# A change to a kernel

A Trainium2 kernel in Tile for eight cores. Each change is traced through the code before it is run; then its result is given, and at the end why.

## The inputs

From the reference program:

~~~python
D_MODEL = 1024
BATCH = 1
SEQ = 1024
DEPTH = 1
SSD_D_INNER = 1024
SSD_HEAD_DIM = 64
SSD_HEADS = SSD_D_INNER // SSD_HEAD_DIM
SSD_GROUPS = 2
SSD_D_STATE = 128
SSD_CONV = 4
SSD_CHUNK = 128
SSD_CONV_DIM = SSD_D_INNER + 2 * SSD_GROUPS * SSD_D_STATE
SSD_NORM_EPS = 1e-5
DA_HEADS = 8
DA_HEAD_DIM = 64
DA_WIDTH = DA_HEADS * 2 * DA_HEAD_DIM
ROPE_THETA = 500000.0
ROPE_DIM = DA_HEAD_DIM // 4
Q_BLOCK = 128
SUBLN_EPS = 1e-5
D_FF = 2816
FFN_CONV = 3
N_BRANCH = 2
NORM_EPS = 1e-6
IN_SPLITS = (
    SSD_D_INNER,
    SSD_D_INNER + SSD_CONV_DIM,
    SSD_D_INNER + SSD_CONV_DIM + SSD_HEADS,
    SSD_D_INNER + SSD_CONV_DIM + SSD_HEADS + DA_WIDTH,
    SSD_D_INNER + SSD_CONV_DIM + SSD_HEADS + 2 * DA_WIDTH,
    SSD_D_INNER + SSD_CONV_DIM + SSD_HEADS + 3 * DA_WIDTH,
)
IN_WIDTH = SSD_D_INNER + SSD_CONV_DIM + SSD_HEADS + 3 * DA_WIDTH + N_BRANCH * D_MODEL
kernel_name = 'hybrid_ssd_diffattn_gated_convffn'
~~~

The reference program's inputs, by name, type and shape, before any split over the cores:

~~~text
x: bfloat16 [1, 1024, 1024]
c: bfloat16 [1, 1024]
w_ada: bfloat16 [1, 1024, 6144]
b_ada: bfloat16 [1, 6144]
pre_norm1_w: bfloat16 [1, 1024]
w_in: bfloat16 [1, 1024, 7696]
conv_ssd_w: bfloat16 [1, 4, 1536]
conv_ssd_b: bfloat16 [1, 1536]
dt_bias: bfloat16 [1, 16]
a_log: bfloat16 [1, 16]
d_skip: bfloat16 [1, 16]
ssd_norm_w: bfloat16 [1, 1024]
w_ssd_o: bfloat16 [1, 1024, 1024]
lambda_q1: bfloat16 [1, 64]
lambda_k1: bfloat16 [1, 64]
lambda_q2: bfloat16 [1, 64]
lambda_k2: bfloat16 [1, 64]
subln_w: bfloat16 [1, 128]
w_attn_o: bfloat16 [1, 1024, 1024]
w_out: bfloat16 [1, 1024, 1024]
post_norm1_w: bfloat16 [1, 1024]
pre_norm2_w: bfloat16 [1, 1024]
w_up: bfloat16 [1, 1024, 5632]
conv_ffn_w: bfloat16 [1, 3, 5632]
conv_ffn_b: bfloat16 [1, 5632]
w_down: bfloat16 [1, 2816, 1024]
post_norm2_w: bfloat16 [1, 1024]
~~~

## The kernel

This version passes the check below. Parts that the changes do not touch are left out, as marked.

~~~python
import numpy as np
import ml_dtypes
import concourse.bass as bass
import concourse.tile as tile
from concourse import mybir
AF = mybir.ActivationFunctionType
ALU = mybir.AluOpType
BF = mybir.dt.bfloat16
F32 = mybir.dt.float32
AX = mybir.AxisListType.X
ALL = [list(range(8))]
NEG = -1.0e30
def input_shard_spec():
    return {}
def _const_bf():
    p = np.arange(128)
    ident = np.eye(128)
    u = (p[:, None] <= p[None, :]).astype(np.float32)
    sl = (p[:, None] > p[None, :]).astype(np.float32)
    mq = np.where(p[None, :] > p[:, None], NEG, 0.0)
    mk = np.where(p[:, None] > p[None, :], NEG, 0.0)
    ones = np.ones((128, 128))
    return np.concatenate([ident, u, sl, mq, mk, ones], axis=1).astype(ml_dtypes.bfloat16)
# ... lines 24 to 38 left out
def kernel(tc, ins, outs):
    nc = tc.nc
    V, S, G, T, Y = nc.vector, nc.scalar, nc.gpsimd, nc.tensor, nc.sync
    out = outs[0]
    pid = nc.partition_id()
    def dep(inst, on):
        tc.add_manual_dep(
            inst.ins, on.ins.name,
            mybir.DependencyInfo(mybir.DependencyClass.Sync, mybir.DependencyReason.DATA),
            reason="stream")
    chain = []
    def stream(out_ap, in_ap, depth=3):
        i = Y.dma_start(out=out_ap, in_=in_ap)
        if len(chain) >= depth:
            dep(i, chain[-depth])
        chain.append(i)
        return i
    with tc.sbuf_pool(name="c", bufs=1) as cp, tc.sbuf_pool(name="w", bufs=1) as wp, \
            tc.sbuf_pool(name="t", bufs=2) as tp, tc.psum_pool(name="ps", bufs=3) as pp:
        def ps(shape, dt=F32, name="ps"):
            return pp.tile(shape, dt, tag="ps", name=name, bufs=3)
        def ps2(name="S"):
            return pp.tile([128, 1024], F32, tag="S", name=name, bufs=2)
        TAGS = {"qb": ("pT", 4), "qr": ("pT", 4), "b512": ("pT", 4), "jk5": ("jk", 2)}
        def tt(shape, dt, name, bufs=2):
            tag, bufs = TAGS.get(name, (name, bufs))
            return tp.tile(shape, dt, tag=tag, name=name, bufs=bufs)
        R2 = 54 * 1024
        PR = R2
        P2 = PR + 32 * 1024
        HR = P2 + 40 * 1024
        def at(shape, dt, name, off):
            return wp.tile(shape, dt, name=name, offset=off)
# ... lines 72 to 81 left out
        wout = at([128, 8, 1024], BF, "wout", 36 * 1024)
        slots = [4096 * i for i in range(9)] + [P2 + 4096 * i for i in range(10)] + [PR + 4096 * i for i in range(8)]
        slots += [36 * 1024 + 4096 * i for i in range(4)] + [0, 4096]
        wup = [at([128, 8, 256], BF, f"wup{i}", slots[i]) for i in range(22)]
        wdn = [at([128, 2, 1024], BF, f"wdn{i}", slots[22 + i]) for i in range(11)]
        og = at([128, 8, 1024], BF, "og", 16384)
        hTo = at([128, 8, 131], BF, "hTo", 43072)
        dgx = [at([128, 128], BF, f"dg{i}", 45184 + 256 * i) for i in range(7)] + [cp.tile([128, 128], BF, name="dg7")]
        gsend = at([128, 8, 2, 128], BF, "gsend", HR + 16448)
        fT = at([128, 22, 128], BF, "fT", HR + 16448)
        xr = at([128, 1027], BF, "xr", P2)
        xc = at([128, 1024], F32, "xc", P2 + 2080)
        xth = at([128, 1024], BF, "xth", P2 + 6176)
        bsend = at([128, 8, 3, 128], BF, "bsend", P2 + 8224)
        bcx = at([128, 4, 128], F32, "bcx", P2 + 14368)
        dec = at([128, 2, 8, 128], BF, "dec", P2)
        cbm = at([128, 8, 128], BF, "cbm", P2 + 4096)
        pvb = at([128, 8, 128], BF, "pvb", P2 + 6144)
        laU = at([128, 8, 2, 128], BF, "laU", P2 + 8224)
        xdt = at([128, 16, 64], BF, "xdt", P2 + 8192)
        xde = at([128, 16, 64], BF, "xde", P2 + 10240)
        eaT = at([128, 1024], BF, "eaT", P2 + 14336)
        B0 = P2 + 16416
        kT = at([128, 1024], BF, "kT", B0)
        qT = at([128, 1024], BF, "qT", B0 + 2048)
        cq = at([128, 2048], BF, "cq", B0 + 4096)
        va = at([128, 8, 128], BF, "va", B0 + 8192)
        brecv = at([128, 8, 3, 128], BF, "brecv", B0 + 10272)
        sz = at([128, 1024], BF, "sz", B0 + 16416)
        xsT = at([128, 1024], BF, "xsT", B0 + 18464)
        ysend = at([128, 8, 128], BF, "ysend", B0 + 20512)
        hT = at([128, 8, 1027], BF, "hT", HR)
        x1 = at([128, 1024], F32, "x1", HR)
        yn = at([128, 8, 128], BF, "yn", HR + 4096)
        ms_ = at([128, 8, 128], BF, "ms_", HR + 6144)
        mT = at([128, 8, 128], BF, "mT", HR + 8192)
        x1b = at([128, 1024], BF, "x1b", HR + 10240)
        hT2 = at([128, 8, 130], BF, "hT2", HR + 12288)
        x2 = at([128, 1024], BF, "x2", HR + 14368)
        w_ada = ins["w_ada"][0]
        w_in = ins["w_in"][0]
        w_up = ins["w_up"][0]
        xd_ = ins["x"][0]
        def kp(ap):
            return ap.rearrange("(k p) n -> p k n", p=128)
        def r128(v):
            return v.rearrange("(k p) -> k p", p=128)
        t1 = cp.tile([106, 128], BF, name="t1")
        S.dma_start(out=t1[0:8, :], in_=r128(ins["c"][0]))
        xo = cp.tile([128, 1024], BF, name="xo")
        stream(xo[:], xd_[bass.ds(pid * 128, 128), :])
        cb = cp.tile([128, 768], BF, name="cb")
        S.dma_start(out=cb[:], in_=nc.inline_tensor(_const_bf(), name="cbf")[:, :])
        IDN, U, SL, MQ, MK, ONE = [cb[:, 128 * i:128 * i + 128] for i in range(6)]
        S.dma_start(out=t1[16:24, :], in_=r128(ins["pre_norm2_w"][0]))
        S.dma_start(out=t1[8:16, :], in_=r128(ins["pre_norm1_w"][0]))
        S.dma_start(out=t1[24:72, :], in_=r128(ins["b_ada"][0]))
        stream(ada1[:], kp(w_ada[:, bass.ds(pid * 256, 256)]))
        for i in range(8):
# ... lines 141 to 143 left out
        pq_ = cp.tile([128, 128], BF, name="pq_")
# ... lines 145 to 155 left out
        def ld(w, n, depth=2):
            for q in range(4):
                stream(w[:, 2 * q:2 * q + 2, :], kp(ins[n][0][256 * q:256 * q + 256, :]), depth)
        def ld_up(i, depth=2):
            o = 256 * (i // 2) + 2816 * (i % 2)
            stream(wup[i][:], kp(w_up[:, o:o + 256]), depth)
        def ld_dn(i):
            stream(wdn[i][:], kp(ins["w_down"][0][256 * i:256 * i + 256, :]))
        ld(wso, "w_ssd_o")
        ld(wao, "w_attn_o")
        nhalf = cp.tile([128, 8], F32, name="nhalf")
        V.memset(nhalf[:], -0.5)
        def rsqrt(dst, src, scale, eps, name):
            n = src.shape[-1]
            tmp = tt([128, n], F32, "rs" + name)
            V.tensor_scalar(tmp[:], src, scale, eps, ALU.mult, ALU.add)
            G.tensor_tensor(dst, tmp[:], nhalf[:, 0:n], ALU.pow)
        pc = ps([128, 8], BF)
        T.transpose(pc[:], t1[0:8, :], IDN[0:8, 0:8])
        ct = cp.tile([128, 8], F32, name="ct")
        V.tensor_copy(ct[:], pc[:])
        cth = cp.tile([128, 8], F32, name="cth")
        S.activation(cth[:], ct[:], AF.Tanh, scale=0.5)
        csl = cp.tile([128, 8], BF, name="csl")
        V.scalar_tensor_tensor(csl[:], cth[:], 1.0, ct[:], ALU.add, ALU.mult)
        def modvec(wt, nb, name, extra=None):
            nt = nb + (extra is not None)
            ms = cp.tile([128, nt], F32, name="ms" + name)
# ... lines 184 to 190 left out
            mg = cp.tile([128, 8, nt], F32, name="mg" + name)
# ... lines 192 to 195 left out
        def own_scale(dst):
            ssx = cp.tile([128, 1], F32, name="ssx")
            jk = tt([128, 1024], BF, "jk")
            S.activation(jk[:], xo[:], AF.Square, accum_out=ssx[:])
            rsqrt(dst, ssx[:], 1.0 / 1024, 1e-6, "x")
# ... lines 201 to 203 left out
        PT0 = cp.tile([128, 72], F32, name="PT0")
        V.tensor_copy(PT0[:], pt0[:])
        wu = ps([128, 512])
        for _ in range(12):
            T.matmul(wu[:], lhsT=IDN, rhs=cb[:, 0:512], start=True, stop=True)
        V.memset(hT[:, :, 0:3], 0.0)
        sh1 = cp.tile([128, 8], F32, name="sh1")
        A1 = cp.tile([128, 8], F32, name="A1")
        for j in range(4):
            first_dg = V.tensor_scalar(dgx[j][:], IDN, m1[:, j, 2:3], None, ALU.mult)
        V.tensor_tensor(sh1[:].rearrange("p (r j) -> p r j", j=2), m1[:, 0:4, 0:2], PT0[:, 24:32].rearrange("p (r j) -> p r j", j=2), ALU.add)
        V.tensor_tensor(A1[:].rearrange("p (r j) -> p r j", j=2), m1[:, 4:8, 0:2], PT0[:, 32:40].rearrange("p (r j) -> p r j", j=2), ALU.add)
        V.scalar_tensor_tensor(A1[:], A1[:], 1.0, PT0[:, 8:16], ALU.add, ALU.mult)
        for j in range(4, 8):
            V.tensor_scalar(dgx[j][:], IDN, m1[:, j, 2:3], None, ALU.mult)
        for g in range(2):
            for k in range(8):
                if k % 4 == 0:
                    big = ps2()
                px = big[:, 512 * (k % 2):512 * (k % 2) + 512] if k % 4 < 2 else ps([128, 512])
                for i in range(4):
                    T.matmul(px[:, 128 * i:128 * i + 128], lhsT=xt[4 * g + i][:, 128 * k:128 * k + 128], rhs=dgx[4 * g + i][:], start=True, stop=True)
                dst = hT[:, k, 3 + 512 * g:3 + 512 * g + 512]
                if k % 2 == 0:
                    S.activation(dst, px[:, 0:512], AF.Identity, bias=sh1[:, k:k + 1], scale=A1[:, k:k + 1])
                else:
                    V.tensor_scalar(dst, px[:, 0:512], A1[:, k:k + 1], sh1[:, k:k + 1], ALU.mult, ALU.add)
        def rows(dst, src):
            dep(G.dma_start(out=dst, in_=src), first_dg)
        rows(t1[72:76, :], r128(ins["conv_ssd_b"][0, 1024:1536]))
        for j in range(4):
            rows(t1[76 + 4 * j:80 + 4 * j, :], r128(ins["conv_ssd_w"][0, j, 1024:1536]))
        rows(t1[92:93, :], ins["conv_ssd_b"][:, bass.ds(pid * 128, 128)])
        rows(t1[93:97, :], ins["conv_ssd_w"][0, :, bass.ds(pid * 128, 128)])
        rows(t1[97:105, :], r128(ins["ssd_norm_w"][0]))
        rows(t1[105:106, :], ins["subln_w"][:, :])
        lamv = cp.tile([128, 4, 64], BF, name="lamv")
        for j, n in enumerate(("lambda_q1", "lambda_k1", "lambda_q2", "lambda_k2")):
            rows(lamv[:, j, :], ins[n][0, :].partition_broadcast(128))
        dtv = cp.tile([128, 2, 2], BF, name="dtv")
        rows(dtv[:, 0, :], ins["dt_bias"][0, bass.ds(pid * 2, 2)].partition_broadcast(128))
        rows(dtv[:, 1, :], ins["a_log"][0, bass.ds(pid * 2, 2)].partition_broadcast(128))
        dsk = cp.tile([128, 1], BF, name="dsk")
        for h in range(2):
            rows(dsk[64 * h:64 * h + 64, :], ins["d_skip"][0, bass.ds(pid * 2 + h, 1)].partition_broadcast(64))
        pn_w = cp.tile([16, 128], BF, name="pn_w")
        rows(pn_w[0:8, :], r128(ins["post_norm1_w"][0]))
        rows(pn_w[8:16, :], r128(ins["post_norm2_w"][0]))
        t2 = cp.tile([88, 128], BF, name="t2")
        t3 = cp.tile([88, 128], BF, name="t3")
        for j in range(2):
            rows(t2[44 * j:44 * j + 44, :], r128(ins["conv_ffn_w"][0, j]))
        rows(t3[0:44, :], r128(ins["conv_ffn_w"][0, 2]))
        rows(t3[44:88, :], r128(ins["conv_ffn_b"][0]))
        pt = ps([128, 106], BF)
        T.transpose(pt[:], t1[:], IDN[0:106, 0:106])
        PT1 = cp.tile([128, 106], F32, name="PT1")
        V.tensor_copy(PT1[:], pt[:])
        hw = cp.tile([128, 25], F32, name="hw")
        V.tensor_scalar(hw[:], PT1[:, 72:97], 0.5, None, ALU.mult)
        def qk_proj(j, g):
            p_ = ps2()
            for k in range(8):
                T.matmul(p_[:, 0:512], lhsT=wqkv[:, k, 128 * j:128 * j + 128], rhs=hT[:, k, 3 + 512 * g:515 + 512 * g], start=k == 0, stop=k == 7)
            qb = tt([128, 512], BF, "qb")
            S.activation(qb[:], p_[:, 0:512], AF.Copy, scale=0.125 if j == 0 else 1.0)
            return qb
        def qk_rot(j, g, qb):
            dst = (qT, kT)[j]
            sl_ = slice(512 * g, 512 * g + 512)
            p2_ = ps([128, 512])
            T.matmul(p2_[:], lhsT=pq_[:], rhs=qb[:], start=True, stop=True)
            qr = tt([128, 512], BF, "qr")
            V.tensor_tensor(qr[:], p2_[:], cq[:, 1024 + 512 * g:1536 + 512 * g], ALU.mult)
            V.tensor_tensor(dst[:, sl_], qb[:], cq[:, sl_], ALU.mult)
            V.tensor_tensor(dst[:, sl_], dst[:, sl_], qr[:], ALU.add)
        dtr = cp.tile([128, 8, 2], F32, name="dtr")
        def v_tiles(i0, n):
            p_ = ps([128, 3, 130])
            for i in range(n):
                for k in range(8):
                    t0 = 3 + 128 * (i0 + i)
                    T.matmul(p_[:, i, :], lhsT=hT[:, k, t0:t0 + 128], rhs=wqkv[:, k, 256:386], start=k == 0, stop=k == 7)
            S.copy(va[:, i0:i0 + n, :], p_[:, 0:n, 0:128])
            V.tensor_copy(dtr[:, i0:i0 + n, :], p_[:, 0:n, 128:130])
        V.memset(xr[:, 0:3], 0.0)
        def xs_half(g):
            px = ps([128, 512])
            for k in range(8):
                T.matmul(px[:], lhsT=wxs[:, k, :], rhs=hT[:, k, 3 + 512 * g:515 + 512 * g], start=k == 0, stop=k == 7)
            S.copy(xr[:, 3 + 512 * g:515 + 512 * g], px[:])
            S.activation(xc[:, 512 * g:512 * g + 512], px[:], AF.Identity, bias=hw[:, 20:21], scale=hw[:, 24:25])
        def a2a(dst, src):
            with tc.collective(replica_groups=ALL, shared_outs=[dst], sems=1) as cc:
                inc = cc.remote_dma_broadcast_einops(dst, src, remote_sem=cc.sems[0], rearrange="R p S f -> S p R f")
                cc.wait_inc(cc.sems[0], inc, acquire=[dst])
        q0 = qk_proj(0, 0)
        k0 = qk_proj(1, 0)
        qk_rot(0, 0, q0)
        q1 = qk_proj(0, 1)
        qk_rot(1, 0, k0)
# ... lines 305 to 307 left out
        qk_rot(1, 1, k1)
        bct = cp.tile([128, 4, 128], BF, name="bct")
        bcs = cp.tile([128, 4, 128], BF, name="bcs")
        def bc_proj(b2):
            pb = ps([128, 2, 131])
            for j in range(2):
                b = 2 * b2 + j
                for k in range(8):
                    T.matmul(pb[:, j, :], lhsT=wbc[:, k, 128 * b:128 * b + 128], rhs=hTo[:, k, :], start=k == 0, stop=k == 7)
            for j in range(2):
                b = 2 * b2 + j
                S.activation(bcx[:, b, :], pb[:, j, 3:131], AF.Identity, bias=hw[:, b:b + 1], scale=hw[:, 16 + b:17 + b])
            for tap in range(3):
                for j in range(2):
                    b = 2 * b2 + j
                    V.scalar_tensor_tensor(bcx[:, b, :], pb[:, j, tap:tap + 128], hw[:, 4 + 4 * tap + b:5 + 4 * tap + b], bcx[:, b, :], ALU.mult, ALU.add)
        def bc_send():
            S.activation(bct[:], bcx[:], AF.Tanh)
            V.scalar_tensor_tensor(bcs[:].rearrange("p a b -> p (a b)"), bct[:].rearrange("p a b -> p (a b)"), 1.0, bcx[:].rearrange("p a b -> p (a b)"), ALU.add, ALU.mult)
            for g in range(2):
                for j in range(2):
                    V.tensor_copy(bsend[:, 4 * g:4 * g + 4, j, :], bcs[:, g + 2 * j, :].unsqueeze(1).to_broadcast([128, 4, 128]))
        def bc_send2():
            pbt = ps([128, 2, 128], BF)
            for g in range(2):
                T.transpose(pbt[:, g, :], bcs[:, g, :], IDN)
            for g in range(2):
                S.copy(bsend[:, 4 * g:4 * g + 4, 2, :], pbt[:, g, :].unsqueeze(1).to_broadcast([128, 4, 128]))
            a2a(brecv[:].rearrange("p r a b -> p r (a b)"), bsend[:].rearrange("p r a b -> p r (a b)"))
        lj = cp.tile([128, 64], F32, name="lj")
        ls = cp.tile([128, 2], F32, name="ls")
        for j in range(2):
            V.scalar_tensor_tensor(lj[:], lamv[:, 2 * j, :], 1.0, lamv[:, 2 * j + 1, :], ALU.mult, ALU.mult, accum_out=ls[:, j:j + 1])
        le = cp.tile([128, 2], F32, name="le")
        S.activation(le[:], ls[:], AF.Exp)
        lamc = cp.tile([128, 2], F32, name="lamc")
        V.memset(lamc[:, 0:1], 1.0)
        V.scalar_tensor_tensor(lamc[:, 1:2], le[:, 1:2], -0.2, le[:, 0:1], ALU.add, ALU.subtract)
        av = cp.tile([128, 2], F32, name="av")
        S.activation(av[:], dtv[:, 1, :], AF.Exp)
        sub8 = cp.tile([128, 1], F32, name="sub8")
        V.tensor_scalar(sub8[:], PT1[:, 105:106], 0.8, None, ALU.mult)
        asend = cp.tile([128, 8, 128], BF, name="asend")
        att = {}
        def a1(i):
            cols = 128 * (i + 1)
            pS = [ps2(), ps2()]
            for lo in range(0, cols, 512):
                hi = min(cols, lo + 512)
                for s in range(2):
                    T.matmul(pS[s][:, lo:hi], lhsT=qT[64 * s:64 * s + 64, 128 * i:128 * i + 128], rhs=kT[64 * s:64 * s + 64, lo:hi], start=True, stop=hi != cols)
            for s in range(2):
                T.matmul(pS[s][:, cols - 128:cols], lhsT=IDN, rhs=MQ, start=False, stop=True)
            nm = tt([128, 2], F32, "nm")
            att["S", i] = (pS, nm)
        def a2max(i, s):
            pS, nm = att["S", i]
            V.reduce_max(nm[:, s:s + 1], pS[s][:, 0:128 * (i + 1)], axis=AX, negate=True)
        def a2exp(i):
            pS, nm = att["S", i]
            cols = 128 * (i + 1)
            sm = tt([128, 2], F32, "sm")
            pr = [tt([128, 1024], BF, "P", 4) for _ in range(2)]
            for s in range(2):
                S.activation(pr[s][:, 0:cols], pS[s][:, 0:cols], AF.Exp, bias=nm[:, s:s + 1], accum_out=sm[:, s:s + 1])
            att["P", i] = (pr, sm)
        def a3(i):
            pr, sm = att["P", i]
            rc = tt([128, 2], F32, "rc")
            V.reciprocal(rc[:], sm[:])
            V.tensor_tensor(rc[:], rc[:], lamc[:], ALU.mult)
            dg = tt([128, 2, 128], BF, "dga")
            for s in range(2):
                V.tensor_scalar(dg[:, s, :], IDN, rc[:, s:s + 1], None, ALU.mult)
            att["P", i] = (pr, dg)
        def c1(i):
            pr, dg = att["P", i]
            pbs = []
            for b0 in range(0, i + 1, 4):
                nb = min(4, i + 1 - b0)
                pt_ = ps([128, 4, 128])
                for j in range(b0, b0 + nb):
                    for s in range(2):
                        T.matmul(pt_[:, j - b0, :], lhsT=pr[s][:, 128 * j:128 * j + 128], rhs=dg[:, s, :], start=s == 0, stop=s == 1)
                pb_ = tt([128, 4, 128], BF, "pT", 4)
                S.copy(pb_[:, 0:nb, :], pt_[:, 0:nb, :])
                pbs.append((b0, nb, pb_))
            att["T", i] = pbs
        def c2(i):
            if i % 4 == 3:
                att["o"] = pp.tile([128, 4, 128], F32, tag="o", name="po", bufs=1)
            po = att["o"]
            for b0, nb, pb_ in att["T", i]:
                for j in range(b0, b0 + nb):
                    T.matmul(po[:, i % 4, :], lhsT=pb_[:, j - b0, :], rhs=va[:, j, :], start=j == 0, stop=j == i)
            oq = tt([128, 128], BF, "oq")
            so = tt([128, 1], F32, "so")
            S.activation(oq[:], po[:, i % 4, :], AF.Square, accum_out=so[:])
            att["O", i] = (po, so)
        def c3(i):
            po, so = att["O", i]
            ro = tt([128, 1], F32, "ro")
            rsqrt(ro[:], so[:], 1.0 / 128, 1e-5, "o")
            att["R", i] = ro
        def c4(i):
            obb = tt([128, 128], BF, "obb")
            V.tensor_scalar(obb[:], att["O", i][0][:, i % 4, :], att["R", i][:], None, ALU.mult)
            att["B", i] = obb
        def d1(i):
            pt2 = ps([128, 128], BF)
            T.transpose(pt2[:], att["B", i][:], IDN)
            S.activation(asend[:, i, :], pt2[:], AF.Copy, scale=sub8[:])
        dt = cp.tile([128, 8, 2], F32, name="dt")
        la = cp.tile([128, 8, 2], F32, name="la")
        de = cp.tile([128, 2, 8, 2], F32, name="de")
        pv = [cp.tile([128, 128], F32, name=f"pv{j}") for j in range(3)]
        dD = cp.tile([128, 128], BF, name="dD")
        dskf = cp.tile([128, 1], F32, name="dskf")
        yrecv = cp.tile([128, 8, 128], BF, name="yrecv")
        grecv = cp.tile([128, 8, 2, 128], BF, name="grecv")
        GB = cp.tile([128, 2, 1024], BF, name="GB")
        CF = cp.tile([128, 4, 44], F32, name="CF")
        A2 = cp.tile([128, 8], F32, name="A2")
        mod2 = cp.tile([128, 32], F32, name="mod2")
        sh2 = mod2[:, 8:16]
        def f_dt1():
            dtb = dtv[:, 0, :].unsqueeze(1).to_broadcast([128, 8, 2])
            V.tensor_tensor(dt[:], dtr[:], dtb, ALU.add)
            S.activation(dt[:], dt[:], AF.Softplus)
        def f_conv():
            for tap in range(3):
                V.scalar_tensor_tensor(xc[:], xr[:, tap:tap + 1024], hw[:, 21 + tap:22 + tap], xc[:], ALU.mult, ALU.add)
        lab = cp.tile([128, 8, 2], BF, name="lab")
        def f_dt2():
            V.scalar_tensor_tensor(la[:], dt[:], -1.0, av[:].unsqueeze(1).to_broadcast([128, 8, 2]), ALU.mult, ALU.mult)
            V.tensor_copy(lab[:], la[:])
            V.tensor_tensor(laU[:], U.unsqueeze(1).unsqueeze(1).to_broadcast([128, 8, 2, 128]), lab[:].unsqueeze(3).to_broadcast([128, 8, 2, 128]), ALU.mult)
        def f_pd():
            pd = ps([128, 32])
            labf = lab[:].rearrange("p c h -> p (c h)")
            T.matmul(pd[:, 0:16], lhsT=SL, rhs=labf, start=True, stop=True)
            T.matmul(pd[:, 16:32], lhsT=ONE, rhs=labf, start=True, stop=True)
            S.activation(de[:].rearrange("p a c h -> p (a c h)"), pd[:], AF.Exp)
        def f_xs2():
            S.activation(xth[:], xc[:], AF.Tanh)
            V.scalar_tensor_tensor(xsT[:], xth[:], 1.0, xc[:], ALU.add, ALU.mult)
            V.tensor_copy(dskf[:], dsk[:])
            V.tensor_scalar(dD[:], IDN, dskf[:], None, ALU.mult)
        def f_z(g):
            pz = ps([128, 512])
            for k in range(8):
                T.matmul(pz[:], lhsT=wz[:, k, :], rhs=hT[:, k, 3 + 512 * g:515 + 512 * g], start=k == 0, stop=k == 7)
            zt = tt([128, 512], F32, "f512", 3)
            S.activation(zt[:], pz[:], AF.Tanh, scale=0.5)
            V.scalar_tensor_tensor(sz[:, 512 * g:512 * g + 512], zt[:], 1.0, pz[:], ALU.add, ALU.mult)
        def f_ea():
            for g in range(2):
                pe = ps([128, 4, 128])
                for h in range(2):
                    T.matmul(pe[64 * h:64 * h + 64, :, :], lhsT=ONE[:, 0:64], rhs=laU[:, 4 * g:4 * g + 4, h, :], start=True, stop=True)
                S.activation(eaT[:, 512 * g:512 * g + 512].rearrange("p (c t) -> p c t", c=4), pe[:], AF.Exp)
        def f_dec(h):
            for g in range(2):
                pe = ps([128, 4, 128])
                T.matmul(pe[:], lhsT=SL, rhs=laU[:, 4 * g:4 * g + 4, h, :], start=True, stop=True)
                S.activation(dec[:, h, 4 * g:4 * g + 4, :], pe[:], AF.Exp)
        def f_xt():
            pxt = ps([128, 8, 128], BF)
            for c in range(8):
                T.transpose(pxt[:, c, :], xsT[:, 128 * c:128 * c + 128], IDN)
            V.tensor_tensor(xdt[:], pxt[:].rearrange("p c (h d) -> p (c h) d", h=2), dt[:].rearrange("p c h -> p (c h)").unsqueeze(2).to_broadcast([128, 16, 64]), ALU.mult)
            V.tensor_tensor(xde[:], xdt[:], de[:, 0].rearrange("p c h -> p (c h)").unsqueeze(2).to_broadcast([128, 16, 64]), ALU.mult)
        def f_cb():
            for g in range(2):
                pcb = ps([128, 4, 128])
                for c in range(4):
                    T.matmul(pcb[:, c, :], lhsT=brecv[:, 4 * g + c, 0, :], rhs=brecv[:, 4 * g + c, 1, :], start=True, stop=True)
                V.tensor_tensor(cbm[:, 4 * g:4 * g + 4, :], pcb[:], U.unsqueeze(1).to_broadcast([128, 4, 128]), ALU.mult)
        def f_wt():
            for h in range(2):
                V.tensor_tensor(dec[:, h], cbm[:], dec[:, h], ALU.mult)
        def f_state():
            V.memset(pvb[:, 0, :], 0.0)
            for g in range(2):
                pst = ps([128, 4, 128])
                for c in range(4):
                    cc_ = 4 * g + c
                    if cc_ == 7:
                        continue
                    T.matmul(pst[:, c, :], lhsT=brecv[:, cc_, 2, :], rhs=xde[:, 2 * cc_:2 * cc_ + 2, :].rearrange("p h d -> p (h d)"), start=True, stop=True)
                for c in range(4):
                    cc_ = 4 * g + c
# ... lines 500 to 507 left out
                    G.tensor_copy(pvb[:, cc_ + 1, :], new[:])
        def f_y(g):
            p1 = ps([128, 512])
            p2 = ps([128, 512])
            T.matmul(p1[:], lhsT=dD[:], rhs=xsT[:, 512 * g:512 * g + 512], start=True, stop=False)
            for c in range(4):
                cc_ = 4 * g + c
                for h in range(2):
                    T.matmul(p1[64 * h:64 * h + 64, 128 * c:128 * c + 128], lhsT=xdt[:, 2 * cc_ + h, :], rhs=dec[:, h, cc_, :], start=False, stop=c == 3)
                T.matmul(p2[:, 128 * c:128 * c + 128], lhsT=pvb[:, cc_, :], rhs=brecv[:, cc_, 1, :], start=True, stop=True)
            ya = tt([128, 512], F32, "f512", 3)
            V.tensor_tensor(ya[:], p2[:], eaT[:, 512 * g:512 * g + 512], ALU.mult)
            V.tensor_tensor(ya[:], ya[:], p1[:], ALU.add)
            V.scalar_tensor_tensor(ysend[:, 4 * g:4 * g + 4, :].rearrange("p a b -> p (a b)"), ya[:], 0.5, sz[:, 512 * g:512 * g + 512], ALU.mult, ALU.mult)
            if g == 1:
                a2a(yrecv[:], ysend[:])
        def f_gate(a, g):
            pg = ps([128, 512])
            for k in range(8):
                T.matmul(pg[:], lhsT=wg[:, k, 128 * a:128 * a + 128], rhs=hT[:, k, 3 + 512 * g:515 + 512 * g], start=k == 0, stop=k == 7)
            S.activation(gsend[:, 4 * g:4 * g + 4, a, :], pg[:].rearrange("p (r t) -> p r t", r=4), AF.Tanh, scale=0.5)
            if a == 1 and g == 1:
                a2a(grecv[:].rearrange("p r a t -> p r (a t)"), gsend[:].rearrange("p r a t -> p r (a t)"))
        def f_gb():
# ... lines 532 to 536 left out
            g12 = cp.tile([128, 16], BF, name="g12")
# ... lines 538 to 541 left out
            gr = cp.tile([16, 128], BF, name="gr")
            V.tensor_copy(gr[:], pgr[:])
            for a in range(2):
                for hf in range(2):
                    pgb = ps([128, 512])
                    for c in range(4):
                        j = 8 * a + 4 * hf + c
                        T.matmul(pgb[:, 128 * c:128 * c + 128], lhsT=IDN[0:16, j:j + 1].to_broadcast([16, 128]), rhs=gr[:], start=True, stop=True)
                    S.copy(GB[:, a, 512 * hf:512 * hf + 512], pgb[:])
            for j, t_ in enumerate((t2, t3)):
                pcf = ps([128, 88], BF)
                T.transpose(pcf[:], t_[:], IDN[0:88, 0:88])
                V.tensor_copy(CF[:, 2 * j:2 * j + 2, :].rearrange("p a b -> p (a b)"), pcf[:])
        def f_yn():
# ... lines 556 to 565 left out
            for g in range(2):
                V.tensor_scalar(dgy[:, g, :], IDN, yrs[:, g:g + 1], None, ALU.mult)
                T.matmul(py[:, g, :], lhsT=ONE, rhs=dgy[:, g, :], start=True, stop=True)
            for r in range(8):
                V.scalar_tensor_tensor(yn[:, r, :], yrecv[:, r, :], PT1[:, 97 + r:98 + r], py[:, r // 4, :], ALU.mult, ALU.mult)
        def f_so(hf):
            pz = ps([128, 4, 128])
            for c in range(4):
                for r in range(8):
                    T.matmul(pz[:, c, :], lhsT=wso[:, r, 512 * hf + 128 * c:512 * hf + 128 * c + 128], rhs=yn[:, r, :], start=r == 0, stop=r == 7)
            V.tensor_tensor(ms_[:, 4 * hf:4 * hf + 4, :], pz[:], grecv[:, 4 * hf:4 * hf + 4, 0, :], ALU.mult)
        def f_early():
            for i in range(9, 13):
                ld_up(i)
        def f_wout():
            ld(wout, "w_out")
        def f_mod2():
            att["m2"] = modvec(ada2, 4, "2")
            for i in range(9):
                ld_up(i)
        order = list(range(7, -1, -1))
        hto = lambda: V.tensor_copy(hTo[:], hT[:, :, bass.ds(pid * 128, 131)])
        f1 = [[lambda: v_tiles(3, 3), lambda: v_tiles(6, 2), hto],
              [lambda: bc_proj(0), lambda: bc_proj(1), f_dt1],
              [lambda: xs_half(1), f_conv],
              [lambda: f_gate(0, 1), f_xs2],
              [lambda: f_gate(1, 0), f_pd],
              [lambda: f_gate(1, 1), f_cb],
              [lambda: f_z(0), f_wout],
              [lambda: f_y(0)]]
        f2 = [[lambda: xs_half(0)],
              [bc_send, f_mod2, bc_send2],
              [lambda: f_gate(0, 0), f_dt2],
              [f_ea, lambda: f_dec(0)],
              [lambda: f_dec(1), f_xt],
              [f_state, f_wt],
              [lambda: f_z(1), f_gb],
              [lambda: f_y(1), f_early]]
        E_ = mybir.EngineType
        with tc.manual_schedule(engines={E_.PE, E_.Activation, E_.DVE}):
            for t_ in range(9):
                cur = order[t_] if t_ < 8 else None
                p1_ = order[t_ - 1] if t_ >= 1 else None
                p2_ = order[t_ - 2] if t_ >= 2 else None
                if cur is not None:
                    a1(cur)
                    a2max(cur, 0)
                    a2max(cur, 1)
                    a2exp(cur)
                if p2_ is not None:
                    c4(p2_)
                    d1(p2_)
                if cur is not None:
                    for f in f1[t_]:
                        f()
                if p1_ is not None:
                    c2(p1_)
                if cur is not None:
                    for f in f2[t_]:
                        f()
                if p1_ is not None:
                    c3(p1_)
                if cur is not None:
                    a3(cur)
                    c1(cur)
            c4(order[7])
            d1(order[7])
        arecv = cp.tile([128, 8, 128], BF, name="arecv")
        a2a(arecv[:], asend[:])
        V.tensor_scalar(grecv[:], grecv[:], 0.5, 0.5, ALU.mult, ALU.add)
        f_yn()
        f_so(0)
        f_so(1)
        pm = ps2()
        first = None
        for hf in range(2):
            p_a = ps([128, 4, 128])
            for c in range(4):
                for r in range(8):
                    i = T.matmul(p_a[:, c, :], lhsT=wao[:, r, 512 * hf + 128 * c:512 * hf + 128 * c + 128], rhs=arecv[:, r, :], start=r == 0, stop=r == 7)
                    first = first or i
            mb = tt([128, 4, 128], BF, "b512")
            gsl = slice(4 * hf, 4 * hf + 4)
            V.tensor_tensor(mb[:], p_a[:], grecv[:, gsl, 1, :], ALU.mult)
            V.tensor_tensor(mT[:, gsl, :], mb[:], ms_[:, gsl, :], ALU.add)
            for r in range(4 * hf, 4 * hf + 4):
                for h2 in range(2):
                    T.matmul(pm[:, 512 * h2:512 * h2 + 512], lhsT=mT[:, r, :], rhs=wout[:, r, 512 * h2:512 * h2 + 512], start=r == 0, stop=r == 7)
        for i in range(13, 19):
            ld_up(i, 3)
            if i == 13:
                dep(chain[-1], first)
        for i in range(19, 22):
            ld_up(i, 3)
        for i in range(9):
            ld_dn(i)
        def row_rsqrt(halves, name):
            st = tt([128, 2], F32, "st" + name)
            for hf in range(2):
                jk = tt([128, 512], BF, "jk5")
                S.activation(jk[:], halves[hf], AF.Square, accum_out=st[:, hf:hf + 1])
            sm = tt([128, 1], F32, "sm" + name)
            V.tensor_scalar(sm[:], st[:, 0:1], st[:, 1:2], 1024e-6, ALU.add, ALU.add)
            r = tt([128, 1], F32, "r" + name)
            G.tensor_tensor(r[:], sm[:], nhalf[:, 0:1], ALU.pow)
            return r
        rm = row_rsqrt([pm[:, 0:512], pm[:, 512:1024]], "m")
        xas = []
        for hf in range(2):
            xa = tt([128, 512], F32, "f512", 3)
            V.tensor_tensor(xa[:], pm[:, 512 * hf:512 * hf + 512], GB[:, 0, 512 * hf:512 * hf + 512], ALU.mult)
            xas.append(xa)
        for hf in range(2):
            sl_ = slice(512 * hf, 512 * hf + 512)
            V.scalar_tensor_tensor(x1b[:, sl_], xas[hf][:], rm[:], xo[:, sl_], ALU.mult, ALU.add)
        st2 = tt([128, 2], F32, "sth")
        for hf in range(2):
# ... lines 683 to 688 left out
        dg2 = cp.tile([128, 128], BF, name="dg2")
# ... lines 690 to 704 left out
        hs = cp.tile([128, 8, 2], BF, name="hs")
        V.tensor_copy(hs[:], hT2[:, :, 128:130])
        hal = cp.tile([128, 9, 16], BF, name="hal")
# ... lines 708 to 714 left out
        def up(b):
            pu = pus[b] = ps([128, 2, 130])
            for a in range(2):
                wt = wup[2 * (b // 2) + a]
                for k in range(8):
                    T.matmul(pu[:, a, 2:130], lhsT=wt[:, k, 128 * (b % 2):128 * (b % 2) + 128], rhs=hT2[:, k, 2:130], start=k == 0, stop=k == 7)
        def up_halo(b):
            pu = pus[b]
            for a in range(2):
                wt = wup[2 * (b // 2) + a]
                for k in range(8):
                    T.matmul(pu[:, a, 0:2], lhsT=wt[:, k, 128 * (b % 2):128 * (b % 2) + 128], rhs=hT2[:, k, 0:2], start=k == 0, stop=k == 7)
        def up_all(b):
            pu = pus[b] = ps([128, 2, 130])
            for a in range(2):
                wt = wup[2 * (b // 2) + a]
                for k in range(8):
                    T.matmul(pu[:, a, :], lhsT=wt[:, k, 128 * (b % 2):128 * (b % 2) + 128], rhs=hT2[:, k, :], start=k == 0, stop=k == 7)
        def conv(b):
            pu = pus[b]
            cv = tt([128, 2, 128], F32, "cv", 3)
            for a in range(2):
                n = 22 * a + b
                S.activation(cv[:, a, :], pu[:, a, 2:130], AF.Identity, bias=CF[:, 3, n:n + 1], scale=CF[:, 2, n:n + 1])
                V.scalar_tensor_tensor(cv[:, a, :], pu[:, a, 1:129], CF[:, 1, n:n + 1], cv[:, a, :], ALU.mult, ALU.add)
                V.scalar_tensor_tensor(cv[:, a, :], pu[:, a, 0:128], CF[:, 0, n:n + 1], cv[:, a, :], ALU.mult, ALU.add)
            ge = tt([128, 128], F32, "ge", 3)
            S.activation(ge[:], cv[:, 0, :], AF.Gelu_apprx_tanh)
            G.tensor_tensor(fT[:, b, :], ge[:], cv[:, 1, :], ALU.mult)
        def down(b):
            for hf in range(2):
                T.matmul(pdn[:, 512 * hf:512 * hf + 512], lhsT=fT[:, b, :], rhs=wdn[b // 2][:, b % 2, 512 * hf:512 * hf + 512], start=b == 0, stop=b == 21)
# ... lines 747 to 774 left out
~~~

## The check

Each version is built for the chip and then run in the instruction-level simulator with its race detector on. The run must end, and the outputs must be finite and agree with the reference within bounds. A version can fail by a data race, a semaphore race, a deadlock, NaN or inf, wrong values, a read of memory that it has not written, or a refusal by the build. The simulator fills memory that was never written with NaN and refuses most reads of bytes that still belong to an earlier tile. Tile gives a tile its slot at its first write; tiles of one tag take their slots in the order in which the code first writes them, while other ready work may be reordered; a deadlock over slots is found when the kernel is built. The race detector takes semaphore waits and drains, with what follows from them, as order. Queue order serves between TensorE's matmuls and transposes, except in the row-tile case below; on another engine it does not order a compute instruction's write after an earlier compute instruction's read, whatever the distance. It also counts as data races, when nothing orders them, two engines on one PSUM bank and 32-partition quadrant, reads included; two matmuls from different row tiles of one tiling mode into one bank and quadrant; and two Pool instructions in which different Q7 cores both read or both write the same 16 partitions, the cores being counted from each operand's start partition. A wait on an engine's compute instruction covers its earlier compute instructions. Most reads of SBUF or PSUM bytes last written under another tensor's name are refused, padding included.

## Change 1, to the kernel above

~~~diff
--- before.py
+++ after.py
@@ -90,26 +90,27 @@
         gsend = at([128, 8, 2, 128], BF, "gsend", HR + 16448)
         fT = at([128, 22, 128], BF, "fT", HR + 16448)
         xr = at([128, 1027], BF, "xr", P2)
-        xc = at([128, 1024], F32, "xc", P2 + 2080)
+        xc = at([128, 1024], BF, "xc", P2 + 2080)
         xth = at([128, 1024], BF, "xth", P2 + 6176)
         bsend = at([128, 8, 3, 128], BF, "bsend", P2 + 8224)
-        bcx = at([128, 4, 128], F32, "bcx", P2 + 14368)
+        bcx = at([128, 4, 128], BF, "bcx", P2 + 14368)
+        bcr = at([128, 4, 131], BF, "bcr", P2 + 4128)
         dec = at([128, 2, 8, 128], BF, "dec", P2)
         cbm = at([128, 8, 128], BF, "cbm", P2 + 4096)
         pvb = at([128, 8, 128], BF, "pvb", P2 + 6144)
-        laU = at([128, 8, 2, 128], BF, "laU", P2 + 8224)
+        laU = at([128, 8, 2, 128], BF, "laU", P2 + 36864)
         xdt = at([128, 16, 64], BF, "xdt", P2 + 8192)
         xde = at([128, 16, 64], BF, "xde", P2 + 10240)
         eaT = at([128, 1024], BF, "eaT", P2 + 14336)
-        B0 = P2 + 16416
+        B0 = P2 + 16384
         kT = at([128, 1024], BF, "kT", B0)
         qT = at([128, 1024], BF, "qT", B0 + 2048)
         cq = at([128, 2048], BF, "cq", B0 + 4096)
         va = at([128, 8, 128], BF, "va", B0 + 8192)
-        brecv = at([128, 8, 3, 128], BF, "brecv", B0 + 10272)
-        sz = at([128, 1024], BF, "sz", B0 + 16416)
-        xsT = at([128, 1024], BF, "xsT", B0 + 18464)
-        ysend = at([128, 8, 128], BF, "ysend", B0 + 20512)
+        brecv = at([128, 8, 3, 128], BF, "brecv", B0 + 10240)
+        sz = at([128, 1024], BF, "sz", B0 + 16384)
+        xsT = at([128, 1024], BF, "xsT", B0 + 18432)
+        ysend = at([128, 8, 128], BF, "ysend", B0 + 20480)
         hT = at([128, 8, 1027], BF, "hT", HR)
         x1 = at([128, 1024], F32, "x1", HR)
         yn = at([128, 8, 128], BF, "yn", HR + 4096)
@@ -261,6 +262,12 @@
         V.tensor_copy(PT1[:], pt[:])
         hw = cp.tile([128, 25], F32, name="hw")
         V.tensor_scalar(hw[:], PT1[:, 72:97], 0.5, None, ALU.mult)
+        cdg = at([128, 20, 128], BF, "cdg", HR + 16448)
+        for n_ in range(16):
+            b, tap = n_ // 4, n_ % 4
+            G.tensor_scalar(cdg[:, n_, :], IDN, hw[:, 4 + 4 * tap + b:5 + 4 * tap + b], None, ALU.mult)
+        for tap in range(4):
+            G.tensor_scalar(cdg[:, 16 + tap, :], IDN, hw[:, 21 + tap:22 + tap], None, ALU.mult)
         def qk_proj(j, g):
             p_ = ps2()
             for k in range(8):
@@ -292,7 +299,14 @@
             for k in range(8):
                 T.matmul(px[:], lhsT=wxs[:, k, :], rhs=hT[:, k, 3 + 512 * g:515 + 512 * g], start=k == 0, stop=k == 7)
             S.copy(xr[:, 3 + 512 * g:515 + 512 * g], px[:])
-            S.activation(xc[:, 512 * g:512 * g + 512], px[:], AF.Identity, bias=hw[:, 20:21], scale=hw[:, 24:25])
+        def xs_conv(g):
+            px = ps([128, 512])
+            sl_ = slice(512 * g, 512 * g + 512)
+            for tap in range(4):
+                T.matmul(px[:], lhsT=cdg[:, 16 + tap, :], rhs=xr[:, tap + 512 * g:tap + 512 * g + 512], start=tap == 0, stop=tap == 3)
+            S.activation(xth[:, sl_], px[:], AF.Tanh, bias=hw[:, 20:21])
+            S.activation(xc[:, sl_], px[:], AF.Identity, bias=hw[:, 20:21])
+            V.scalar_tensor_tensor(xsT[:, sl_], xth[:, sl_], 1.0, xc[:, sl_], ALU.add, ALU.mult)
         def a2a(dst, src):
             with tc.collective(replica_groups=ALL, shared_outs=[dst], sems=1) as cc:
                 inc = cc.remote_dma_broadcast_einops(dst, src, remote_sem=cc.sems[0], rearrange="R p S f -> S p R f")
@@ -314,13 +328,14 @@
                 b = 2 * b2 + j
                 for k in range(8):
                     T.matmul(pb[:, j, :], lhsT=wbc[:, k, 128 * b:128 * b + 128], rhs=hTo[:, k, :], start=k == 0, stop=k == 7)
-            for j in range(2):
-                b = 2 * b2 + j
-                S.activation(bcx[:, b, :], pb[:, j, 3:131], AF.Identity, bias=hw[:, b:b + 1], scale=hw[:, 16 + b:17 + b])
-            for tap in range(3):
-                for j in range(2):
-                    b = 2 * b2 + j
-                    V.scalar_tensor_tensor(bcx[:, b, :], pb[:, j, tap:tap + 128], hw[:, 4 + 4 * tap + b:5 + 4 * tap + b], bcx[:, b, :], ALU.mult, ALU.add)
+            S.copy(bcr[:, 2 * b2:2 * b2 + 2, :], pb[:])
+        def bc_conv():
+            pb = ps([128, 4, 128])
+            for b in range(4):
+                for tap in range(4):
+                    T.matmul(pb[:, b, :], lhsT=cdg[:, 4 * b + tap, :], rhs=bcr[:, b, tap:tap + 128], start=tap == 0, stop=tap == 3)
+            for b in range(4):
+                S.activation(bcx[:, b, :], pb[:, b, :], AF.Identity, bias=hw[:, b:b + 1])
         def bc_send():
             S.activation(bct[:], bcx[:], AF.Tanh)
             V.scalar_tensor_tensor(bcs[:].rearrange("p a b -> p (a b)"), bct[:].rearrange("p a b -> p (a b)"), 1.0, bcx[:].rearrange("p a b -> p (a b)"), ALU.add, ALU.mult)
@@ -355,11 +370,12 @@
             for lo in range(0, cols, 512):
                 hi = min(cols, lo + 512)
                 for s in range(2):
-                    T.matmul(pS[s][:, lo:hi], lhsT=qT[64 * s:64 * s + 64, 128 * i:128 * i + 128], rhs=kT[64 * s:64 * s + 64, lo:hi], start=True, stop=hi != cols)
+                    first = T.matmul(pS[s][:, lo:hi], lhsT=qT[64 * s:64 * s + 64, 128 * i:128 * i + 128], rhs=kT[64 * s:64 * s + 64, lo:hi], start=True, stop=hi != cols)
             for s in range(2):
                 T.matmul(pS[s][:, cols - 128:cols], lhsT=IDN, rhs=MQ, start=False, stop=True)
             nm = tt([128, 2], F32, "nm")
             att["S", i] = (pS, nm)
+            return first
         def a2max(i, s):
             pS, nm = att["S", i]
             V.reduce_max(nm[:, s:s + 1], pS[s][:, 0:128 * (i + 1)], axis=AX, negate=True)
@@ -393,16 +409,14 @@
                 S.copy(pb_[:, 0:nb, :], pt_[:, 0:nb, :])
                 pbs.append((b0, nb, pb_))
             att["T", i] = pbs
+        po = pp.tile([128, 4, 128], F32, tag="o", name="po", bufs=1)
         def c2(i):
-            if i % 4 == 3:
-                att["o"] = pp.tile([128, 4, 128], F32, tag="o", name="po", bufs=1)
-            po = att["o"]
             for b0, nb, pb_ in att["T", i]:
                 for j in range(b0, b0 + nb):
-                    T.matmul(po[:, i % 4, :], lhsT=pb_[:, j - b0, :], rhs=va[:, j, :], start=j == 0, stop=j == i)
+                    T.matmul(po[:, i % 2, :], lhsT=pb_[:, j - b0, :], rhs=va[:, j, :], start=j == 0, stop=j == i)
             oq = tt([128, 128], BF, "oq")
             so = tt([128, 1], F32, "so")
-            S.activation(oq[:], po[:, i % 4, :], AF.Square, accum_out=so[:])
+            S.activation(oq[:], po[:, i % 2, :], AF.Square, accum_out=so[:])
             att["O", i] = (po, so)
         def c3(i):
             po, so = att["O", i]
@@ -411,7 +425,7 @@
             att["R", i] = ro
         def c4(i):
             obb = tt([128, 128], BF, "obb")
-            V.tensor_scalar(obb[:], att["O", i][0][:, i % 4, :], att["R", i][:], None, ALU.mult)
+            S.activation(obb[:], att["O", i][0][:, i % 2, :], AF.Copy, scale=att["R", i][:])
             att["B", i] = obb
         def d1(i):
             pt2 = ps([128, 128], BF)
@@ -434,14 +448,12 @@
             dtb = dtv[:, 0, :].unsqueeze(1).to_broadcast([128, 8, 2])
             V.tensor_tensor(dt[:], dtr[:], dtb, ALU.add)
             S.activation(dt[:], dt[:], AF.Softplus)
-        def f_conv():
-            for tap in range(3):
-                V.scalar_tensor_tensor(xc[:], xr[:, tap:tap + 1024], hw[:, 21 + tap:22 + tap], xc[:], ALU.mult, ALU.add)
         lab = cp.tile([128, 8, 2], BF, name="lab")
         def f_dt2():
             V.scalar_tensor_tensor(la[:], dt[:], -1.0, av[:].unsqueeze(1).to_broadcast([128, 8, 2]), ALU.mult, ALU.mult)
             V.tensor_copy(lab[:], la[:])
-            V.tensor_tensor(laU[:], U.unsqueeze(1).unsqueeze(1).to_broadcast([128, 8, 2, 128]), lab[:].unsqueeze(3).to_broadcast([128, 8, 2, 128]), ALU.mult)
+            for g in range(2):
+                G.tensor_tensor(laU[:, 4 * g:4 * g + 4], U.unsqueeze(1).unsqueeze(1).to_broadcast([128, 4, 2, 128]), lab[:, 4 * g:4 * g + 4].unsqueeze(3).to_broadcast([128, 4, 2, 128]), ALU.mult)
         def f_pd():
             pd = ps([128, 32])
             labf = lab[:].rearrange("p c h -> p (c h)")
@@ -449,8 +461,6 @@
             T.matmul(pd[:, 16:32], lhsT=ONE, rhs=labf, start=True, stop=True)
             S.activation(de[:].rearrange("p a c h -> p (a c h)"), pd[:], AF.Exp)
         def f_xs2():
-            S.activation(xth[:], xc[:], AF.Tanh)
-            V.scalar_tensor_tensor(xsT[:], xth[:], 1.0, xc[:], ALU.add, ALU.mult)
             V.tensor_copy(dskf[:], dsk[:])
             V.tensor_scalar(dD[:], IDN, dskf[:], None, ALU.mult)
         def f_z(g):
@@ -587,49 +597,58 @@
         hto = lambda: V.tensor_copy(hTo[:], hT[:, :, bass.ds(pid * 128, 131)])
         f1 = [[lambda: v_tiles(3, 3), lambda: v_tiles(6, 2), hto],
               [lambda: bc_proj(0), lambda: bc_proj(1), f_dt1],
-              [lambda: xs_half(1), f_conv],
-              [lambda: f_gate(0, 1), f_xs2],
-              [lambda: f_gate(1, 0), f_pd],
-              [lambda: f_gate(1, 1), f_cb],
-              [lambda: f_z(0), f_wout],
-              [lambda: f_y(0)]]
+              [bc_conv, f_dt2, lambda: xs_conv(0)],
+              [lambda: xs_conv(1), f_xs2, f_pd, f_ea, lambda: f_dec(0)],
+              [lambda: f_dec(1), f_xt, f_cb],
+              [f_state, f_wt],
+              [lambda: f_y(0)],
+              [lambda: f_gate(1, 0), f_early]]
         f2 = [[lambda: xs_half(0)],
-              [bc_send, f_mod2, bc_send2],
-              [lambda: f_gate(0, 0), f_dt2],
-              [f_ea, lambda: f_dec(0)],
-              [lambda: f_dec(1), f_xt],
-              [f_state, f_wt],
-              [lambda: f_z(1), f_gb],
-              [lambda: f_y(1), f_early]]
-        E_ = mybir.EngineType
-        with tc.manual_schedule(engines={E_.PE, E_.Activation, E_.DVE}):
-            for t_ in range(9):
-                cur = order[t_] if t_ < 8 else None
-                p1_ = order[t_ - 1] if t_ >= 1 else None
-                p2_ = order[t_ - 2] if t_ >= 2 else None
-                if cur is not None:
-                    a1(cur)
-                    a2max(cur, 0)
-                    a2max(cur, 1)
-                    a2exp(cur)
-                if p2_ is not None:
-                    c4(p2_)
-                    d1(p2_)
-                if cur is not None:
-                    for f in f1[t_]:
-                        f()
-                if p1_ is not None:
-                    c2(p1_)
-                if cur is not None:
-                    for f in f2[t_]:
-                        f()
-                if p1_ is not None:
-                    c3(p1_)
-                if cur is not None:
-                    a3(cur)
-                    c1(cur)
-            c4(order[7])
-            d1(order[7])
+              [lambda: xs_half(1), f_mod2],
+              [bc_send, lambda: f_z(0), bc_send2],
+              [lambda: f_z(1)],
+              [lambda: f_gate(0, 0)],
+              [lambda: f_gate(0, 1), f_gb],
+              [lambda: f_y(1)],
+              [lambda: f_gate(1, 1), f_wout]]
+        def nosync(inst, on):
+            tc.add_manual_dep(
+                inst.ins, on.ins.name,
+                mybir.DependencyInfo(mybir.DependencyClass.NoSync, mybir.DependencyReason.DATA),
+                reason="order")
+        def warm(n, after):
+            for _ in range(n):
+                nosync(T.matmul(po[:, 2:4, :], lhsT=IDN, rhs=cb[:, 0:256], start=True, stop=True), after)
+        firsts = []
+        for t_ in range(9):
+            cur = order[t_] if t_ < 8 else None
+            p1_ = order[t_ - 1] if t_ >= 1 else None
+            p2_ = order[t_ - 2] if t_ >= 2 else None
+            if cur is not None:
+                firsts.append(a1(cur))
+                a2max(cur, 0)
+                a2max(cur, 1)
+                a2exp(cur)
+            if p2_ is not None:
+                c4(p2_)
+                d1(p2_)
+            if cur is not None:
+                for f in f1[t_]:
+                    f()
+            if p1_ is not None:
+                c2(p1_)
+            if cur is not None:
+                for f in f2[t_]:
+                    f()
+            if p1_ is not None:
+                c3(p1_)
+            if cur is not None:
+                a3(cur)
+                c1(cur)
+        c4(order[7])
+        d1(order[7])
+        for i_ in firsts:
+            warm(16, i_)
         arecv = cp.tile([128, 8, 128], BF, name="arecv")
         a2a(arecv[:], asend[:])
         V.tensor_scalar(grecv[:], grecv[:], 0.5, 0.5, ALU.mult, ALU.add)
~~~

### Trace

1. Hunks in order.
- Offsets: `xc` and `bcx` become bf16. `bcr` is new at P2+4128. `laU` moves to P2+36864. `B0` drops by 32, and `brecv`, `sz`, `xsT`, `ysend` move down.
- `cdg` is new at HR+16448 and holds 20 diagonals written by Pool.
- `xs_half` loses its `xc` write. `xs_conv` is new (tag ps).
- `bc_proj` only copies to `bcr`. `bc_conv` is new (tag ps).
- `a1` returns a matmul.
- `po` is one tile for all blocks, columns `i % 2`. `c4` moves to ScalarE.
- `f_conv` is removed. `laU` is built on Pool in two halves. `f_xs2` shrinks.
- f1/f2 are reordered, `manual_schedule` is removed, and `warm` matmuls go into `po[:, 2:4, :]`.

2. Layout relative to P2, in bytes: xr 0..2054, xc 2080..4128, bcr 4128..5176 (4·131·2 = 1048), xth 6176..8224, bsend 8224..14368, bcx 14368..15392. These live together and are disjoint, also with 32-byte padding (xr to 2080, bcr to 5184). The later set is dec 0..4096, cbm 4096..6144, pvb 6144..8192, xdt 8192..10240, xde 10240..12288, eaT 14336..16384. From B0 = 16384: kT, qT, cq, va to 26624, brecv 26624..32768, sz to 34816, xsT to 36864, ysend 36864..38912, laU 36864..40960. HR is P2+40960, so laU ends exactly there.

3. Is any old tile used in code after a new tile overwrites it?
- dec over xr/xc: `f_dec(0)` follows `xs_conv(1)` in trip 3, the last reader of both.
- eaT over bsend's last 32 bytes and bcx: `f_ea` is trip 3; `bc_send2` is trip 2.
- cbm over xc's tail and bcr: `f_cb` is trip 4; `bc_conv` is trip 2.
- xdt over xth's last 32 bytes: `f_xt` is trip 4; xth ends in trip 3.
- pvb over xth: trip 5.
- ysend over laU: `f_y(0)` is trip 6; the last laU read is `f_dec(1)` in trip 4.

No pair crosses.

4. `cdg` is 20·128·2 = 5120 bytes, HR+16448..HR+21568. hT is 16432 bytes and pads to 16448, so it does not touch. fT reaches HR+22080, so the region does not grow. gsend covers the same start; its first write is `f_gate(0, 0)` in trip 4 and the last cdg read is `xs_conv(1)` in trip 3. Tiles placed in lines 72 to 81 are left out; no claim is made about them.

5. Weight loads. `f_early` writes wup9..12 at P2..P2+16384 in trip 7, f1. The readers there (dec, pvb, xdt, eaT) end with `f_y(1)` in trip 6, f2. `f_mod2` stays in trip 1. `f_wout` moves later, to the end of trip 7, behind every projection. wup18 at P2+36864 comes after the loop, behind ysend's send.

6. Convolution indices. `hw[:, 4 + 4 * tap + b]` at tap 3 gives 16+b, the old scale column. `hw[:, 21 + tap]` at tap 3 gives 24, also the old one. Rhs `xr[:, tap + 512 * g : ...+512]` ends at 3+512+512 = 1027, the width. For g=0 it ends at 515, so only half 0 and the memset columns are needed. bcr reads 3..131 at tap 3. Bias columns are 20 and b, as before. Half-scaled weights in a bf16 diagonal only lose an exponent step, since t1 is bf16. New rounding falls on tap inputs and on xc/bcx, which were soon rounded to bf16 in xsT/bcs. Values stay at bf16 level.

7. PSUM in `bc_conv`: four groups share a bank, each starting with start=True. The Trainium skill's PSUM page says this clears bits over the whole bank and not data. Groups b=0..3 run one after another, so no open group loses its bits. `xs_conv` holds one group.

8. Operands. Pool reads IDN, hw, U and lab and writes cdg and laU, all SBUF and all from partition 0, so each Q7 core keeps its own partitions. laU's views have three free dims, [4,2,128]. `c4` takes a [128,1] fp32 scale with Copy, the form `d1` already uses; ScalarE may read PSUM.

9. Producers before readers, in code order:
- lab in trip 2 before `f_pd`, `f_ea`.
- de in trip 3 before `f_xt`.
- brecv in trip 2 before `f_cb`, `f_state`, `f_y`.
- `f_dec(1)` in trip 4 before `f_wt` in trip 5.
- sz halves in trips 2 and 3.
- dD in trip 3.
- all four gsend quarters before the send in `f_gate(1, 1)`.
- `att["m2"]` in trip 1 before `f_gb` in trip 5, whose body is partly left out.

10. `po` over the trips: `c2(7)` writes column 1 in trip 1. In trip 2 `c4(7)` is coded before `c2(6)` writes column 0, and in trip 3 `c4(6)` before `c2(5)` writes column 1. Last, `c2(0)` comes in trip 8 and `c4(order[7])` after it. Old data survives until read, because each block's `c4` is coded before the next `c2`.

11. Could a `warm` matmul slip between the matmuls of a c2 group? On the chip its start=True would clear that group's bits, and the next accumulating matmul would overwrite: wrong values. The manual edges to `firsts` give only a lower bound, and `manual_schedule` is gone. However, warm is traced after the last `c4`, which is a ScalarE read of the same bank of the same tensor. Tile tracks dependencies at bank level and serializes two engines on one bank, so every warm waits for `c4(0)`'s read. That read follows `c2(0)`, which follows the earlier groups through their own ScalarE reads. All 128 warms therefore run behind every group. The same dependency removes a bank conflict with the Square and Copy reads. Nothing reads columns 2 and 3.

12. Slots without the manual schedule. Banks: ps 3, S 2×2, o 1, total 8. Run in code order, S needs two slots per trip, freed by `a2exp`. pT holds two blocks from `c1`, freed by the next `c2`, which precedes the next `c1`. P holds four. `f_y` uses two ps slots. Since first writes follow code order and code order is feasible, no slot cycle appears. The backward-pointing NoSync edges close none.

13. Collectives: the `a2a` sends are now B/C, y, gates, attention. All cores share the program, so a Pool wait for one exchange needs only sends that do not depend on Pool work coded after it. Row tiles in `a1` still write separate `pS[0]` and `pS[1]`.

14. Nothing found fails on the printed lines. The riskiest new access is `warm` writing `po[:, 2:4, :]` with start=True beside c2 groups; the final `c4(order[7])` read of that bank, coded ahead of the warms, closes it. The remaining doubt is the left-out placements under `cdg` and the scheduler's freedom without the manual order. The forecast is a pass.

Verdict before the run: it passes the check (chance of passing: 73 in 100).

### Result

The version passed the check.

## Why change 1 passed

A near version deadlocked:

~~~text
concourse.bass_interp.DeadlockException: Deadlock detected!
Tile bcr_181 (needed by I-727, InstTensorCopy from kernel.py::331) is waiting for a slot of tag 'offset=103456 bytes=1056 bufs=1 align_bytes=32' of pool 'w' (bufs=1); live tiles on the bytes of that tag's free slots: kT_189.
Tile P_1073 (needed by I-1075, InstActivation from kernel.py::388) is waiting for a slot of tag 'P' (without tag= or offset=, a tile's tag is its name) of pool 't' (bufs=4); all of that tag's slots are held by P_860, P_861, P_979, P_980.
[cut]
~~~

From that version to this one:

~~~diff
--- before.py
+++ after.py
@@ -95,21 +95,21 @@
         bsend = at([128, 8, 3, 128], BF, "bsend", P2 + 8224)
         bcx = at([128, 4, 128], BF, "bcx", P2 + 14368)
-        bcr = at([128, 4, 131], BF, "bcr", P2 + 15392)
+        bcr = at([128, 4, 131], BF, "bcr", P2 + 4128)
         dec = at([128, 2, 8, 128], BF, "dec", P2)
         cbm = at([128, 8, 128], BF, "cbm", P2 + 4096)
         pvb = at([128, 8, 128], BF, "pvb", P2 + 6144)
-        laU = at([128, 8, 2, 128], BF, "laU", P2 + 8224)
+        laU = at([128, 8, 2, 128], BF, "laU", P2 + 36864)
         xdt = at([128, 16, 64], BF, "xdt", P2 + 8192)
         xde = at([128, 16, 64], BF, "xde", P2 + 10240)
         eaT = at([128, 1024], BF, "eaT", P2 + 14336)
-        B0 = P2 + 16416
+        B0 = P2 + 16384
         kT = at([128, 1024], BF, "kT", B0)
         qT = at([128, 1024], BF, "qT", B0 + 2048)
         cq = at([128, 2048], BF, "cq", B0 + 4096)
         va = at([128, 8, 128], BF, "va", B0 + 8192)
-        brecv = at([128, 8, 3, 128], BF, "brecv", B0 + 10272)
-        sz = at([128, 1024], BF, "sz", B0 + 16416)
-        xsT = at([128, 1024], BF, "xsT", B0 + 18464)
-        ysend = at([128, 8, 128], BF, "ysend", B0 + 20512)
+        brecv = at([128, 8, 3, 128], BF, "brecv", B0 + 10240)
+        sz = at([128, 1024], BF, "sz", B0 + 16384)
+        xsT = at([128, 1024], BF, "xsT", B0 + 18432)
+        ysend = at([128, 8, 128], BF, "ysend", B0 + 20480)
         hT = at([128, 8, 1027], BF, "hT", HR)
         x1 = at([128, 1024], F32, "x1", HR)
~~~

The easiest place to break was the fixed-offset packing. A tile placed by `offset=` gets its bytes at its first write, and only once every live tile on those bytes is released (the rule the message shows).

P2 is 88064. In the near version `bcr` sat at P2 + 15392 = 103456, the offset in the message. Its padded 1056 bytes end at 104512. `B0 = P2 + 16416` put `kT` at 104480, so 32 bytes overlap.

`kT` is first written by `qk_rot` and read by every `a1`, the last in trip 7. `S.copy(bcr[:, 2 * b2:2 * b2 + 2, :], pb[:])` comes in trip 1 and feeds `bc_conv` in trip 2. The copy waits for `kT`. Later attention stalls on the held `P` slots, likely because the work that frees them is behind that copy; the message is cut.

Now `bcr` is at P2 + 4128, padded end P2 + 5184. `xc` ends at P2 + 4128 and `xth` starts at P2 + 6176. `cbm`, which covers `bcr`, is first written by `f_cb` in trip 4, after `bc_conv`.

The same hunk moves `laU` off `bsend`: at P2 + 8224, `f_dt2` would have written `laU` before `bc_send` needed those bytes, with readers until trip 4. No message names this; its effect alone was not run.

On a chip. No chip run of this version is shown, and a pass in the simulator leaves that open.

The trace in hindsight. The forecast was right. Steps 2 and 3 decided it: they place `bcr` at 4128..5176, padded to 5184, clear of `kT` at 16384, and show each overlay that step 3 lists written after its predecessor's last reader. Step 13 is loose in "a Pool wait for one exchange": `cc.wait_inc(cc.sems[0], inc, acquire=[dst])` has no `block_collective=True`, so the call itself executes nothing, and later accesses of `dst` wait. The conclusion survives. Step 3's list leaves out `xdt` and `xde` over `bsend`; `bsend` is sent in trip 2 and `f_xt` writes in trip 4, so they are clear. Step 4 left lines 72 to 81 open and step 9 the body of `f_gb`; the pass settles, for the simulator, the placements there and the doubt in step 14 about order without `manual_schedule`.

To carry over. When a change adds or moves tiles at fixed offsets, add each padded size to its offset and compare it with every tile live from first write to last read, especially a long-lived neighbour such as `kT`.
